# A change to a kernel

A Trainium2 kernel in raw Bass. Each change is traced through the code before it is run; then its result is given, and at the end why.

## The inputs

From the reference program:

~~~python
D_MODEL = 1024
BATCH = 1
SEQ = 1024
DEPTH = 1
CHUNK = 64
Q_BLOCK = 128
HEAD_DIM = 64
A_HEADS = 4
A_VDIM = 2 * HEAD_DIM
B_HEADS = 8
B_LEFT_CHUNKS = 8
B_BAND = (B_LEFT_CHUNKS + 1) * CHUNK
B_REL_CLIP = 128
C_HEADS = 8
T5_BUCKETS = 32
T5_MAX_DIST = 2048
N_BRANCH = 3
A_QK_W = A_HEADS * 2 * HEAD_DIM
A_V_W = A_HEADS * A_VDIM
B_W = B_HEADS * HEAD_DIM
C_W = C_HEADS * HEAD_DIM
IN_WIDTH = 2 * A_QK_W + A_V_W + 3 * B_W + 3 * C_W + C_HEADS + N_BRANCH * D_MODEL
D_FF = -(-8 * D_MODEL // (3 * 256)) * 256
RMS_EPS = 1e-6
NEG_INF = -1e30
kernel_name = "hybrid_gated_diff_band_forget_block"
_drawn_inputs = setup_inputs
def setup_inputs(seed: int = 0) -> dict:
    key = jax.random.key(seed)
    ks = jax.random.split(key, 20)
    f32 = jnp.float32
    nrm = lambda k, shape, s: jax.random.normal(k, shape, f32) * s
    return {
        "x": nrm(ks[0], (BATCH, SEQ, D_MODEL), 1.0),
        "norm_mix_g": 1.0 + nrm(ks[1], (DEPTH, D_MODEL), 0.05),
        "w_in": nrm(ks[2], (DEPTH, D_MODEL, IN_WIDTH), D_MODEL ** -0.5),
        "b_forget": jax.random.uniform(ks[3], (DEPTH, C_HEADS), f32, 2.0, 6.0),
        "diff_lambda": nrm(ks[4], (DEPTH, 4, HEAD_DIM), 0.1),
        "diff_subln_g": 1.0 + nrm(ks[5], (DEPTH, A_VDIM), 0.05),
        "t5_table": nrm(ks[6], (T5_BUCKETS, A_HEADS), 0.5),
        "b_rel_table": nrm(ks[7], (DEPTH, B_REL_CLIP + CHUNK, B_HEADS), 0.5),
        "w_br_a": nrm(ks[8], (DEPTH, A_V_W, D_MODEL), A_V_W ** -0.5),
        "w_br_b": nrm(ks[9], (DEPTH, B_W, D_MODEL), B_W ** -0.5),
        "w_br_c": nrm(ks[10], (DEPTH, C_W, D_MODEL), C_W ** -0.5),
        "w_out": nrm(ks[11], (DEPTH, D_MODEL, D_MODEL), D_MODEL ** -0.5),
        "norm_ffn_g": 1.0 + nrm(ks[12], (DEPTH, D_MODEL), 0.05),
        "w_gate_up": nrm(ks[13], (DEPTH, D_MODEL, 2 * D_FF), D_MODEL ** -0.5),
        "w_down": nrm(ks[14], (DEPTH, D_FF, D_MODEL), D_FF ** -0.5),
        "final_norm_g": 1.0 + nrm(ks[15], (D_MODEL,), 0.05),
    }
def setup_inputs(seed=0):
    import zlib
    import numpy as np
    out = dict(_drawn_inputs(seed))
    spreads = {}
    factors = {'diff_lambda': 50.801}
    for name, (base, spread) in spreads.items():
        noise = np.random.default_rng([zlib.crc32(name.encode()), seed]).standard_normal(out[name].shape)
        drawn = base * np.exp(spread * noise) if base else spread * noise
        out[name] = __import__('jax').numpy.asarray(drawn.astype(out[name].dtype))
    for name, factor in factors.items():
        out[name] = (out[name] * factor).astype(out[name].dtype)
    return out
~~~

## The kernel

This version passes the check below. Parts that the changes do not touch are left out, as marked.

~~~python
import math
from contextlib import ExitStack
import numpy as np
import concourse.bass as bass
from concourse import mybir
F32 = mybir.dt.float32
F32R = mybir.dt.float32r
ALU = mybir.AluOpType
ACT = mybir.ActivationFunctionType
AX = mybir.AxisListType
P = 128
D = 1024
# ... lines 13 to 33 left out
UNITS = 12
UPB = UNITS // N_BRANCH
STEPS = 16
# ... lines 37 to 58 left out
def turns_of(branch):
    return [s for s in range(STEPS) if branch > 0 or s % 2 == 1]
# ... lines 61 to 64 left out
UNIT_CHUNKS = [chunks_through(b, STEPS - 1) for b in range(N_BRANCH)]
# ... lines 66 to 88 left out
def counts(b, it, du):
# ... lines 90 to 92 left out
    return dict(unit=unit, local=local, step=STEPS * unit, chunks=chunks, outs=UNIT_OUTS * unit,
                banks=chunks + V_CHUNKS * unit)
def build(nc, x, norm_mix_g, w_in, b_forget, diff_lambda, diff_subln_g, t5_table, b_rel_table,
# ... lines 96 to 106 left out
    x_tiles = x[0].rearrange("(t p) d -> p t d", p=P)
    w_in_k = w_in[0].rearrange("(k p) n -> p k n", p=P)
    with ExitStack() as whole:
        sb = lambda name, shape, dt=F32: whole.enter_context(nc.sbuf_tensor(name, shape, dt))
        keep = dict(
            ident_r=sb("ident_r", [P, P], F32R),
            c_col=sb("c_col", [P, TT * C_HEADS]), neg_lam=sb("neg_lam", [P, 1]),
            gain_mix=sb("gain_mix", [P, KT]), gain_sub=sb("gain_sub", [P, 1]),
            gain_ffn=sb("gain_ffn", [P, KT]),
            h_hi=sb("h_hi", [P, KT, T], F32R), h_lo=sb("h_lo", [P, KT, T], F32R),
            bias=sb("bias", [P, 2, 2, T]),
            gate_first=sb("gate_first", [P, T]),
            w_raw=sb("w_raw", [P, 2, KT, P]),
            w_hi=sb("w_hi", [P, 2, KT, P], F32R), w_lo=sb("w_lo", [P, 2, KT, P], F32R),
        )
        keep["x_loaded"] = [whole.enter_context(nc.semaphore(f"x_loaded{t}")) for t in range(TT)]
        keep["heads_stored"] = whole.enter_context(nc.semaphore("heads_stored"))
        ps = whole.enter_context(nc.psum_tensor("ps", [P, 8 * HALF], F32))
        block_norm(nc, ps, keep, scratch, x_tiles, norm_mix_g, w_in_k, b_forget, diff_lambda,
                   diff_subln_g, t5_table, b_rel_table, norm_ffn_g, t5_onehot, rel_onehot)
        block_attention(nc, ps, keep, scratch, w_in_k, w_br_b)
        with ExitStack() as late:
            merged = late.enter_context(nc.sbuf_tensor("merged", [P, KT * T], F32))
            keep["act_hi"] = late.enter_context(nc.sbuf_tensor("act_hi", [P, BR_K, T], F32R))
            keep["act_lo"] = late.enter_context(nc.sbuf_tensor("act_lo", [P, BR_K, T], F32R))
            block_merge(nc, ps, keep, scratch, merged, w_in_k, (w_br_a, w_br_b, w_br_c), w_out)
            block_ffn(nc, ps, keep, merged, x_tiles, w_out, w_gate_up, w_down, final_norm_g, out)
def bank(ps, n, width=HALF, rows=P):
    return ps[0:rows, n * HALF:n * HALF + width]
def three_passes(nc, out, w_hi, w_lo, x_hi, x_lo, first, last):
    nc.tensor.matmul(out, w_hi, x_hi, start=first, stop=False)
    nc.tensor.matmul(out, w_hi, x_lo, start=False, stop=False)
    return nc.tensor.matmul(out, w_lo, x_hi, start=False, stop=last)
def block_norm(nc, ps, keep, scratch, x_tiles, norm_mix_g, w_in_k, b_forget, diff_lambda, diff_subln_g,
               t5_table, b_rel_table, norm_ffn_g, t5_onehot, rel_onehot):
    h_hi, h_lo = keep["h_hi"], keep["h_lo"]
    with ExitStack() as ctx:
        sb = lambda name, shape, dt=F32: ctx.enter_context(nc.sbuf_tensor(name, shape, dt))
        sem = lambda name: ctx.enter_context(nc.semaphore(name))
# ... lines 146 to 197 left out
        block = ctx.enter_context(nc.Block())
        @block.sync
        def _(sp):
# ... lines 201 to 210 left out
            def load_slab(w, part):
                sp.dma_start(keep["w_raw"][:, w % 2, :, :], w_in_k[:, :, part * BR_W:part * BR_W + P]).then_inc(slab_loaded[w], 16)
# ... lines 213 to 228 left out
            sp.dma_start(keep["w_raw"][:, 1, :, :], w_in_k[:, :, BR_W + P:BR_W + 2 * P]).then_inc(next_loaded, 16)
# ... lines 230 to 235 left out
        def _(pool):
# ... lines 237 to 248 left out
            for w in range(3):
                pool.wait_ge(slab_high, w + 1)
                for k in range(0, KT, LOW_K):
                    part = (slice(None), w % 2, slice(k, k + LOW_K))
                    last = nc.gpsimd.tensor_tensor(keep["w_lo"][part], keep["w_raw"][part], keep["w_hi"][part].bitcast(F32), ALU.subtract)
# ... lines 254 to 256 left out
        def _(act):
# ... lines 258 to 264 left out
            def scale(t):
                act.wait_ge(rstd_done, t // 4 + 1)
                nc.scalar.activation(x_all[:, t, :], x_all[:, t, :], ACT.Copy, scale=rstd[:, t:t + 1]).then_inc(scaled_act, 1)
            def h_high(g):
                half, k = divmod(g, KT)
                act.wait_ge(turned, g + 1)
                nc.scalar.activation(h_hi[:, k, half * HALF:(half + 1) * HALF], turn_bank(g), ACT.Copy,
                                     scale=keep["gain_mix"][:, k:k + 1]).then_inc(h_hi_done, 1)
            def slab_hi(w):
# ... lines 274 to 276 left out
                nc.scalar.activation(keep["w_hi"][:, w % 2, :, :], keep["w_raw"][:, w % 2, :, :], ACT.Copy).then_inc(slab_high, 1)
            def forget_low(half):
                act.wait_ge(logit, half + 1)
                nc.scalar.activation(z_low[:, half * HALF:(half + 1) * HALF], bank(ps, FORGET_BANK + half)[LOW_ROW:LOW_ROW + 8, :],
                                     ACT.Copy).then_inc(z_low_done, 1)
# ... lines 282 to 291 left out
            for raw, high, _ in tables:
                nc.scalar.activation(high, raw, ACT.Copy).then_inc(table_high, 1)
            act.wait_ge(small_loaded, 32)
            act.wait_ge(made, 4)
            nc.scalar.activation(wf_both[:, :, 0:8], wf[:, :, :], ACT.Copy).then_inc(wf_high, 1)
# ... lines 297 to 304 left out
            for n in range(len(a_cuts) + len(b_cuts)):
                dst, src = cut_out(n)
                act.wait_ge(vec_ready, n + 1)
                nc.scalar.activation(dst, src, ACT.Copy).then_inc(vec_out, 1)
# ... lines 309 to 325 left out
        def _(dve):
# ... lines 327 to 335 left out
            def stats(half):
# ... lines 337 to 343 left out
                dve.sem_inc(rstd_done, 1)
                for t in range(4 * half, 4 * half + 3):
                    nc.vector.tensor_scalar(x_all[:, t, :], x_all[:, t, :], rstd[:, t:t + 1], None, ALU.mult).then_inc(scaled, 1)
            def h_low(g):
# ... lines 348 to 350 left out
                nc.vector.scalar_tensor_tensor(out=h_lo[part], in0=turn_bank(g), scalar=keep["gain_mix"][:, k:k + 1],
                                               in1=h_hi[part].bitcast(F32), op0=ALU.mult, op1=ALU.subtract).then_inc(h_lo_done, 1)
# ... lines 353 to 360 left out
            for n, (raw, high, low) in enumerate(tables):
                dve.wait_ge(table_high, n + 1)
                nc.vector.tensor_tensor(low, raw, high.bitcast(F32), ALU.subtract).then_inc(table_low, 1)
# ... lines 364 to 369 left out
            nc.vector.tensor_tensor(wf_both[:, :, LOW_ROW:LOW_ROW + 8], wf[:, :, :], wf_both[:, :, 0:8].bitcast(F32), ALU.subtract).then_inc(wf_split, 1)
# ... lines 371 to 391 left out
            link(nc.vector.tensor_tensor(lam_dot[:, 0:1], lam_exp[:, 0:1], lam_exp[:, 1:2], ALU.subtract))
            link(nc.vector.tensor_scalar(keep["neg_lam"][:, :], lam_dot[:, 0:1], LAM_INIT, -1.0, ALU.add, ALU.mult))
            dve.wait_ge(log_done, 2)
            nc.vector.scalar_tensor_tensor(out=lf[:, :], in0=z[:, :], scalar=0.0, in1=lg[:, :], op0=ALU.min, op1=ALU.subtract).then_inc(lf_done, 1)
# ... lines 396 to 402 left out
        def _(pe):
# ... lines 404 to 446 left out
            def project(w, half):
                cols = slice(half * HALF, (half + 1) * HALF)
                pe.wait_ge(slab_low, w + 1)
                for k in range(KT):
                    last = three_passes(nc, bank(ps, 2 * w + half), keep["w_hi"][:, w, k, :], keep["w_lo"][:, w, k, :],
# ... lines 452 to 465 left out
            project(0, 0)
# ... lines 467 to 469 left out
            project(0, 1).then_inc(k_projected, 1)
            project(1, 0)
            project(1, 1)
# ... lines 473 to 483 left out
def block_attention(nc, ps, keep, scratch, w_in_k, w_br_b):
    h_hi, h_lo, ident = keep["h_hi"], keep["h_lo"], keep["ident_r"][:, :].bitcast(F32)
    with ExitStack() as ctx:
        sb = lambda name, shape, dt=F32: ctx.enter_context(nc.sbuf_tensor(name, shape, dt))
        sem = lambda name: ctx.enter_context(nc.semaphore(name))
# ... lines 489 to 493 left out
        w_raw, w_hi, w_lo = keep["w_raw"], keep["w_hi"], keep["w_lo"]
        with ExitStack() as first:
            sa = lambda name, shape, dt=F32: first.enter_context(nc.sbuf_tensor(name, shape, dt))
# ... lines 497 to 507 left out
        w_loaded = [sem("w_loaded0"), sem("w_loaded1")]
        w_hi_done, w_split = sem("w_hi_done"), sem("w_split")
# ... lines 510 to 546 left out
        LAST_SLAB = 3 * UNITS - 1
        block = ctx.enter_context(nc.Block())
        @block.sync
        def _(sp):
            def load_slab(w):
# ... lines 552 to 554 left out
                sp.wait_ge(w_split, w - 1)
                sp.dma_start(w_raw[:, w % 2, :, :], w_in_k[:, :, col:col + P]).then_inc(w_loaded[w % 2], 16)
# ... lines 557 to 582 left out
            sp.sem_inc(heads_stored, 16)
            sp.sem_inc(w_loaded[0], 32)
            sp.sem_inc(w_loaded[1], 32)
            load_bias(0)
            shift_k(0)
            for unit in range(UNITS):
# ... lines 589 to 598 left out
                elif unit + 2 == UNITS:
                    sp.wait_ge(w_split, LAST_SLAB)
                    sp.dma_start(w_raw[:, 0, :, :], w_in_k[:, :, GATE_COL + D:GATE_COL + D + P]).then_inc(w_loaded[0], 16)
                    sp.wait_ge(w_split, LAST_SLAB + 1)
                    sp.dma_start(w_raw[:, 1, 0:BR_K, :], w_br_b[0].rearrange("(k p) n -> p k n", p=P)[:, :, 0:P]).then_inc(w_loaded[1], 16)
                    sp.wait_ge(w_split, LAST_SLAB + 2)
                    sp.dma_start(w_raw[:, 0, :, :], w_in_k[:, :, GATE_COL + D + P:GATE_COL + D + 2 * P]).then_inc(w_loaded[0], 16)
# ... lines 606 to 609 left out
            sp.wait_ge(w_loaded[0], 8 * (LAST_SLAB + 1) + 32)
        @block.gpsimd
        def _(pool):
# ... lines 613 to 622 left out
            def split_lo(w, end=KT):
                pool.wait_ge(w_hi_done, w + 1)
                for k in range(0, end, LOW_K):
                    part = (slice(None), w % 2, slice(k, k + LOW_K))
                    last = nc.gpsimd.tensor_tensor(w_lo[part], w_raw[part], w_hi[part].bitcast(F32), ALU.subtract)
                last.then_inc(w_split, 1)
                pool.wait_ge(w_split, w + 1)
            pool.sem_inc(w_split, 3)
# ... lines 631 to 643 left out
            split_lo(LAST_SLAB + 1)
            split_lo(LAST_SLAB + 2, BR_K)
        @block.scalar
        def _(act):
            def split_hi(w, slot, pair):
                act.wait_ge(w_loaded[slot], 16 * pair + 16)
                nc.scalar.activation(w_hi[:, slot, :, :], w_raw[:, slot, :, :], ACT.Copy).then_inc(w_hi_done, 1)
            def project_out(unit, g, par):
                cols, src = slice((g % 2) * HALF, (g % 2 + 1) * HALF), proj_bank(unit, g)
                act.wait_ge(proj_ready, 6 * unit + (g + 1))
                if isinstance(unit, int) and unit == UNITS:
                    nc.scalar.activation(keep["gate_first"][:, cols], src, ACT.Copy).then_inc(proj_out, 1)
                elif g >= 4:
                    nc.scalar.activation(v_fm[:, cols], src, ACT.Copy).then_inc(proj_out, 1)
                elif g < 2:
                    nc.scalar.activation(k_st[0:HD, par, 0, cols], src[0:HD, :], ACT.Copy).then_inc(proj_hi, 1)
                    nc.scalar.activation(k_st[HD:P, par, 2, cols], src[HD:P, :], ACT.Copy).then_inc(proj_hi, 1)
                else:
                    nc.scalar.activation(q_st[0:HD, par, 0, cols], src[0:HD, :], ACT.Copy, scale=HD ** -0.5).then_inc(proj_hi, 1)
                    nc.scalar.activation(q_st[HD:P, par, 1, cols], src[HD:P, :], ACT.Copy, scale=HD ** -0.5).then_inc(proj_hi, 1)
            def v_hi(b, c, lc, par):
# ... lines 665 to 671 left out
                nc.scalar.activation(dst, src, ACT.Copy).then_inc(turned_hi, 1)
            def exp(b, c, s):
                n = tiles_of(b, place_of(b, s)[0])[1] * P
                if b == 2:
                    act.wait_ge(shift_ready, STEPS * (c["unit"] - 2 * UPB) + (s + 1))
# ... lines 677 to 682 left out
            def scale_probs(b, c, s):
                row = probs_of(b, s)[:, 0:tiles_of(b, place_of(b, s)[0])[1] * P]
                act.wait_ge(rinv_ready, UPB * UNIT_OUTS + STEPS * (c["unit"] - UPB) + (s + 1))
                nc.scalar.activation(row, row, ACT.Copy, scale=rinv[:, s % 4:s % 4 + 1]).then_inc(scaled[0], 1)
            def chunks_hi(b, c, s):
                done, tile = chunks_through(b, s - 1), 0
                i, m = place_of(b, s)
                for j, size in enumerate(chunks_of(b, i)):
                    lc = done + j
                    act.wait_ge(turned, c["banks"] + (V_CHUNKS + lc + 1))
                    if b == 0:
                        if lc >= 4:
                            act.wait_ge(pv_chunk, c["chunks"] + (lc - 3))
                        nc.scalar.activation(pta_hi[:, lc % 4, 0:size * P], turn_bank[lc % 2][:, 0:size * P], ACT.Copy).then_inc(turned_hi, 1)
                    else:
                        nc.scalar.activation(turned_place(ptb_hi, b, i, m, tile, size),
                                             turn_bank[lc % 2][:, 0:size * P].rearrange("p (t q) -> p t q", q=P),
                                             ACT.Copy).then_inc(turned_hi, 1)
                    tile += size
            def o_low_a(c, i):
                act.wait_ge(pv_chunk, c["chunks"] + chunks_through(0, 2 * i + 1))
                act.wait_ge(rinv_ready, c["outs"] + (i + 1))
                nc.scalar.activation(o_low[:, i % 2 * P:(i % 2 + 1) * P], pv_bank[:, P:2 * P], ACT.Copy,
                                     scale=rinv[:, 2 * (i % 4):2 * (i % 4) + 1]).then_inc(o_low_ready, 1)
            def o_low_bc(c, g):
                m = g % 2
                near, far = slice(m * HD, (m + 1) * HD), slice((1 - m) * HD, (2 - m) * HD)
                act.wait_ge(pv_group, GROUPS * (c["unit"] - UPB) + (g + 1))
                nc.scalar.activation(o_low[near, :], pv_half(g)[far, :], ACT.Copy).then_inc(o_low_ready, 1)
            def unit_body(b, it, du, last=False):
                c = counts(b, it, du)
                slab = 3 * (c["unit"] + 1)
                turns = turns_of(b)
                exp(b, c, 0)
                exp(b, c, 1)
                for lc in range(V_CHUNKS):
                    v_hi(b, c, lc, du)
                if b > 0:
                    scale_probs(b, c, 0)
# ... lines 722 to 727 stand in the diff
                        act.wait_ge(w_loaded[1], 8 * LAST_SLAB + 24)
                        nc.scalar.activation(w_hi[:, 1, 0:BR_K, :], w_raw[:, 1, 0:BR_K, :], ACT.Copy).then_inc(w_hi_done, 1)
                    if not last and s in SPLIT_AT[b]:
                        j = SPLIT_AT[b][s]
                        odd = 3 * (du + 1) + j
                        act.wait_ge(proj_ready, 2 * (slab + (j - 1)))
                        split_hi(slab + j, odd % 2, 6 * b + 3 * it + odd // 2)
                    if s >= 3 and s % 2 == 1:
                        if b == 0:
                            o_low_a(c, (s - 3) // 2)
                        else:
                            o_low_bc(c, (s - 3) // 2)
                    if s in turns:
                        chunks_hi(b, c, s)
                    if b > 0 and s % 2 == 1 and s + 1 < STEPS:
                        scale_probs(b, c, s + 1)
                    if s + 2 < STEPS:
                        exp(b, c, s + 2)
            act.sem_inc(w_hi_done, 3)
# ... lines 747 to 763 left out
        def _(dve):
            def project_low(unit, g, par):
# ... lines 766 to 769 left out
                if g < 2:
                    nc.vector.tensor_tensor(k_st[0:HD, par, 1, cols], src[0:HD, :],
                                            k_st[0:HD, par, 0, cols].bitcast(F32), ALU.subtract)
                    dve.wait_ge(proj_hi, 8 * unit + (2 * g + 2))
                    nc.vector.tensor_tensor(k_st[HD:P, par, 3, cols], src[HD:P, :],
                                            k_st[HD:P, par, 2, cols].bitcast(F32), ALU.subtract).then_inc(proj_out, 1)
                else:
                    nc.vector.scalar_tensor_tensor(out=q_st[HD:P, par, 0, cols], in0=src[0:HD, :], scalar=HD ** -0.5,
                                                   in1=q_st[0:HD, par, 0, cols].bitcast(F32), op0=ALU.mult, op1=ALU.subtract)
                    dve.wait_ge(proj_hi, 8 * unit + (2 * g + 2))
                    nc.vector.scalar_tensor_tensor(out=q_st[0:HD, par, 1, cols], in0=src[HD:P, :], scalar=HD ** -0.5,
                                                   in1=q_st[HD:P, par, 1, cols].bitcast(F32), op0=ALU.mult,
                                                   op1=ALU.subtract).then_inc(proj_out, 1)
            def v_low(b, c, lc, par):
# ... lines 784 to 791 left out
                nc.vector.tensor_tensor(lo, src, hi.bitcast(F32), ALU.subtract).then_inc(turned_out, 1)
            def read_scores(b, c, s):
# ... lines 794 to 801 left out
                if b < 2:
                    dve.sem_inc(scores_seen, 1)
# ... lines 804 to 808 left out
                if b == 2:
# ... lines 810 to 812 left out
                    nc.vector.tensor_scalar(shift[:, col], neg_max[:, col], c_q, c_q, ALU.subtract, ALU.add).then_inc(shift_ready, 1)
            def chunks_low(b, c, s):
                done, tile = chunks_through(b, s - 1), 0
                i, m = place_of(b, s)
                for j, size in enumerate(chunks_of(b, i)):
                    lc = done + j
                    dve.wait_ge(turned_hi, c["banks"] + (V_CHUNKS + lc + 1))
                    if b == 0:
                        nc.vector.tensor_tensor(pta_lo[:, lc % 4, 0:size * P], turn_bank[lc % 2][:, 0:size * P],
                                                pta_hi[:, lc % 4, 0:size * P].bitcast(F32), ALU.subtract).then_inc(turned_out, 1)
                    else:
                        nc.vector.tensor_tensor(turned_place(ptb_lo, b, i, m, tile, size),
                                                turn_bank[lc % 2][:, 0:size * P].rearrange("p (t q) -> p t q", q=P),
                                                turned_place(ptb_hi, b, i, m, tile, size).bitcast(F32),
                                                ALU.subtract).then_inc(turned_out, 1)
                    tile += size
            def scale_probs(b, c, s):
                turns = STEPS * (c["unit"] - UPB) + (s + 1)
# ... lines 831 to 864 left out
            def unit_body(b, it, du, project=True):
# ... lines 866 to 879 left out
                for s in range(STEPS + 2):
                    if b > 0 and project and s in EVAC_AT[b]:
                        project_low(c["unit"] + 1, EVAC_AT[b][s], 1 - du)
                    if s + 2 < STEPS:
                        read_scores(b, c, s + 2)
                    if b == 0 and s % 2 == 0 and s < STEPS:
                        mix_maps(c, s // 2)
                    if b > 0 and s + 1 < STEPS:
                        scale_probs(b, c, s + 1)
                    if s in turns:
                        chunks_low(b, c, s)
                    if b == 0 and s in EVAC_AT[b]:
                        project_low(c["unit"] + 1, EVAC_AT[b][s], 1 - du)
                    if s >= 3 and s % 2 == 1:
                        if b == 0:
# ... lines 895 to 900 stand in the diff
            nc.vector.tensor_copy(causal_r[:, :], mask_tile).then_inc(causal_done, 1)
            for b in range(2):
                with dve.Fori(0, UPB // 2) as it:
                    unit_body(b, it, 0)
                    unit_body(b, it, 1)
            unit_body(2, 0, 0)
            unit_body(2, 0, 1)
            unit_body(2, 1, 0)
            unit_body(2, 1, 1, project=False)
        @block.tensor
        def _(pe):
            def piece(unit, n, slot):
                g, part = divmod(n, GROUP_PIECES)
                j = g // 2
                cols = slice((g % 2) * HALF, (g % 2 + 1) * HALF)
                if part == 0 and g % 2 == 0:
                    pe.wait_ge(w_split, 3 * unit + (j + 1))
# ... lines 918 to 920 left out
                for k in range(PIECE_K * part, PIECE_K * (part + 1)):
                    last = three_passes(nc, proj_bank(unit, g), w_hi[:, slot, k, :], w_lo[:, slot, k, :],
# ... lines 923 to 925 left out
            def score(b, c, s, last):
# ... lines 927 to 935 left out
                if s == STEPS // 2 and not last:
# ... lines 937 to 955 left out
            def turn_probs(b, c, s):
# ... lines 957 to 961 left out
                else:
                    pe.wait_ge(scaled[s % 2], STEPS // 2 * (c["unit"] - UPB) + (s // 2 + 1))
# ... lines 964 to 1004 left out
            def unit_body(b, it, du, last=False):
# ... lines 1006 to 1021 left out
                for s in range(STEPS + 1):
                    if s + 2 < STEPS:
# ... lines 1024 to 1032 left out
            pe.sem_inc(proj_ready, 4)
# ... lines 1034 to 1043 left out
            unit_body(2, 1, 1, last=True)
def block_merge(nc, ps, keep, scratch, merged, w_in_k, w_br, w_out):
    h_hi, h_lo, ident = keep["h_hi"], keep["h_lo"], keep["ident_r"][:, :].bitcast(F32)
    with ExitStack() as ctx:
        sb = lambda name, shape, dt=F32: ctx.enter_context(nc.sbuf_tensor(name, shape, dt))
        sem = lambda name: ctx.enter_context(nc.semaphore(name))
        o_flat = keep["bias"].rearrange("p u m t -> p (u m t)")
        o_in = o_flat.rearrange("p (t f) -> p t f", t=TT)
        o_hi = [sb("o_hi", [P, BR_K, T], F32R), keep["act_hi"]]
        o_lo = [sb("o_lo", [P, BR_K, T], F32R), keep["act_lo"]]
        g_raw, g_hi, g_lo = (keep[n][:, 0, :, :] for n in ("w_raw", "w_hi", "w_lo"))
        b_raw, b_hi, b_lo = (keep[n][:, 1, 0:BR_K, :] for n in ("w_raw", "w_hi", "w_lo"))
        sig, prod = sb("gate_sigmoid", [P, 2, HALF]), sb("gated", [P, 2, HALF])
        o_tile = sb("heads_tile", [P, BR_W])
        sq = sb("sub_square", [P, 2, BR_W])
        ssq, mean, root, inv, tmp, rstd = (sb("sub_" + n, [P, TT * A_HEADS]) for n in ("ssq", "mean", "root", "inv", "tmp", "rstd"))
        b_rest_loaded, c_loaded, a_loaded = sem("b_heads_loaded"), sem("c_heads_loaded"), sem("a_heads_loaded")
        g_loaded, g_high, g_split = sem("gate_w_loaded"), sem("gate_w_hi"), sem("gate_w_split")
        b_loaded, b_high, b_split = sem("branch_w_loaded"), sem("branch_w_hi"), sem("branch_w_split")
        squared, ssq_done, mean_done, root_done = sem("sub_squared"), sem("sub_ssq"), sem("sub_mean"), sem("sub_root")
        chain = sem("merge_chain")
        out_loaded, out_high, out_low = sem("w_out_loaded"), sem("w_out_hi"), sem("w_out_lo")
        m_high, m_low = sem("merged_first_hi"), sem("merged_first_lo")
        staged, turned, o_hi_done, o_lo_done = sem("heads_staged"), sem("o_turned"), sem("o_hi_done"), sem("o_lo_done")
        gate_ready, branch_ready = sem("gate_ready"), sem("branch_ready")
        sig_done, gated, summed = sem("sig_done"), sem("gated_done"), sem("merge_summed")
        ORDER = (1, 2, 0)
        TURNS = TT
        LAST = N_BRANCH * KT - 1
        def over_tiles(eng, b, body):
            body(0, KT * b)
            if b == 0:
                body(1, 1)
            end = KT - 1 if b == N_BRANCH - 1 else KT
            with eng.Fori(2 if b == 0 else 1, end) as nt:
# ... lines 1079 to 1087 left out
        block = ctx.enter_context(nc.Block())
        @block.sync
        def _(sp):
# ... lines 1091 to 1100 left out
            for b in range(N_BRANCH):
                br = w_br[ORDER[b]][0].rearrange("(k p) n -> p k n", p=P)
                def slabs(nt, q):
                    if isinstance(q, int) and q <= 1:
                        sp.sem_inc(g_loaded, 16)
                    else:
                        if not isinstance(q, int):
                            sp.wait_ge(g_split, 1)
                        sp.wait_ge(g_split, q)
                        sp.dma_start(g_raw, w_in_k[:, :, bass.ds(nt * P + (GATE_COL + ORDER[b] * D), P)]).then_inc(g_loaded, 16)
                    if isinstance(q, int) and q == 0:
                        sp.sem_inc(b_loaded, 16)
# ... lines 1113 to 1126 left out
            for n, used in ((2, g_split), (3, b_split)):
                sp.wait_ge(used, LAST + 1)
                sp.dma_start(keep["w_raw"][:, n % 2, :, :].rearrange("p k n -> p (k n)"), out_w[n]).then_inc(out_loaded, 16)
            sp.wait_ge(out_loaded, 64)
        @block.scalar
        def _(act):
            def gate_hi(q):
                act.wait_ge(g_loaded, 16 * q + 16)
                if not isinstance(q, int) or q:
                    act.wait_ge(gate_ready, 2 * q)
                nc.scalar.activation(g_hi, g_raw, ACT.Copy).then_inc(g_high, 1)
            def part_high(b, t):
                if b == 0 and t == 2 * EARLY_UNITS:
                    act.wait_ge(b_rest_loaded, 16)
                if b == 1 and isinstance(t, int) and t == 0:
                    act.wait_ge(c_loaded, 16 * UPB)
                nc.scalar.activation(flat(o_hi[b])[:, bass.ds(t * HALF, HALF)], o_flat[:, bass.ds(t * HALF, HALF)],
                                     ACT.Copy).then_inc(o_hi_done, 1)
            def o_high(b, t):
                if ORDER[b] != 0:
                    part_high(b, t)
                    return
                act.wait_ge(turned, t + 1)
                nc.scalar.activation(o_hi[b % 2][:, :, bass.ds(t * P, P)], turn_view(t), ACT.Copy,
# ... lines 1151 to 1157 stand in the diff
                    o_high(b, TURNS - 1)
                if not isinstance(q, int) or q:
                    act.wait_ge(b_loaded, 16 * q + 16)
                    act.wait_ge(branch_ready, 2 * q)
                    nc.scalar.activation(b_hi, b_raw, ACT.Copy).then_inc(b_high, 1)
                if isinstance(q, int) and q == LAST:
                    act.wait_ge(summed, 2 * KT + 4)
                    act.wait_ge(out_loaded, 32)
                    for k in range(2):
                        nc.scalar.activation(keep["act_hi"][:, 2 + k, :], merged[:, k * T:(k + 1) * T], ACT.Copy).then_inc(m_high, 1)
                        nc.scalar.activation(keep["act_hi"][:, k, :], out_raw[k], ACT.Copy).then_inc(out_high, 1)
                for half in range(2):
                    act.wait_ge(gate_ready, 2 * q + (half + 1))
                    if not isinstance(q, int) or q:
                        act.wait_ge(gated, 2 * q + (half - 1))
                    src = keep["gate_first"][:, half * HALF:(half + 1) * HALF] if isinstance(q, int) and q == 0 else bank(ps, half)
                    nc.scalar.activation(sig[:, half, :], src, ACT.Sigmoid).then_inc(sig_done, 1)
                    if b == N_BRANCH - 1 and isinstance(nt, int) and nt == 0 and half == 0:
                        o_high(b, TURNS - 1)
                if b < N_BRANCH - 1 and not (isinstance(nt, int) and nt == 0):
                    o_high(b + 1, nt - 1)
                if not (isinstance(q, int) and q in (0, LAST)):
                    gate_hi(q + 1)
                if b == N_BRANCH - 2 and isinstance(nt, int):
                    act.wait_ge(a_loaded, 16)
                    for t in range(TT):
                        if t >= 2:
                            act.wait_ge(ssq_done, t - 1)
# ... lines 1186 to 1192 stand in the diff
        @block.vector
        def _(dve):
            chained = [0]
            def link(ins):
                chained[0] += 1
                ins.then_inc(chain, 1)
                dve.wait_ge(chain, chained[0])
            def gate_low(q):
                dve.wait_ge(g_high, q + 1)
                nc.vector.tensor_tensor(g_lo, g_raw, g_hi.bitcast(F32), ALU.subtract).then_inc(g_split, 1)
            def o_low(b, t):
                dve.wait_ge(o_hi_done, t + (TURNS * b + 1))
                if ORDER[b] != 0:
                    cols = bass.ds(t * HALF, HALF)
                    nc.vector.tensor_tensor(flat(o_lo[b])[:, cols], o_flat[:, cols], flat(o_hi[b])[:, cols].bitcast(F32),
                                            ALU.subtract).then_inc(o_lo_done, 1)
                    return
                part = o_lo[b % 2][:, :, bass.ds(t * P, P)]
                nc.vector.scalar_tensor_tensor(out=part, in0=turn_view(t), scalar=keep["gain_sub"][:, :],
                                               in1=o_hi[b % 2][:, :, bass.ds(t * P, P)].bitcast(F32),
                                               op0=ALU.mult, op1=ALU.subtract).then_inc(o_lo_done, 1)
            def norm_heads():
                for t in range(TT):
                    dve.wait_ge(squared, t + 1)
                    nc.vector.tensor_reduce(ssq[:, t * A_HEADS:(t + 1) * A_HEADS], sq[:, t % 2, :].rearrange("p (h f) -> p h f", f=P),
                                            AX.X, ALU.add).then_inc(ssq_done, 1)
                dve.wait_ge(ssq_done, TT)
                nc.vector.tensor_scalar(mean[:, :], ssq[:, :], 1.0 / P, EPS, ALU.mult, ALU.add).then_inc(mean_done, 1)
                dve.wait_ge(mean_done, 1)
                dve.wait_ge(root_done, 1)
                newton_rstd(nc, link, rstd[:, :], mean[:, :], root[:, :], inv[:, :], tmp[:, :])
            def stage(t):
                dve.wait_ge(turned, t)
                src = o_in[:, bass.ds(t, 1), :].rearrange("p t f -> p (t f)")
                split = lambda ap: ap.rearrange("p (h f) -> p h f", h=A_HEADS)
                gains = rstd[:, bass.ds(t * A_HEADS, A_HEADS)].rearrange("p (h f) -> p h f", f=1)
                nc.vector.tensor_tensor(split(o_tile[:, :]), split(src), gains.to_broadcast([P, A_HEADS, P]),
# ... lines 1230 to 1236 stand in the diff
                    o_low(b, TURNS - 1)
                if not isinstance(q, int) or q:
                    dve.wait_ge(b_high, q + 1)
                    nc.vector.tensor_tensor(b_lo, b_raw, b_hi.bitcast(F32), ALU.subtract).then_inc(b_split, 1)
                if b == N_BRANCH - 1 and isinstance(nt, int) and nt == 0:
                    o_low(b, TURNS - 1)
                if b < N_BRANCH - 1 and not (isinstance(nt, int) and nt == 0):
                    o_low(b + 1, nt - 1)
                if isinstance(q, int) and q == LAST:
                    split_first()
                elif not (isinstance(q, int) and q == 0):
                    gate_low(q + 1)
                for half in range(2):
# ... lines 1250 to 1253 left out
                                            ALU.mult).then_inc(gated, 1)
                    if b:
                        dve.wait_ge(gated, 2 * q + (half + 1))
                        nc.vector.tensor_tensor(dst, dst, prod[:, half, :], ALU.add).then_inc(summed, 1)
                if b == N_BRANCH - 2 and isinstance(nt, int):
                    norm_heads()
                if b == N_BRANCH - 2:
                    stage(nt)
            def split_first():
                for k in range(2):
                    dve.wait_ge(m_high, k + 1)
                    nc.vector.tensor_tensor(keep["act_lo"][:, 2 + k, :], merged[:, k * T:(k + 1) * T],
                                            keep["act_hi"][:, 2 + k, :].bitcast(F32), ALU.subtract).then_inc(m_low, 1)
# ... lines 1267 to 1273 stand in the diff
        @block.tensor
        def _(pe):
            def turn(t):
                pe.wait_ge(staged, t + 1)
                pe.wait_ge(o_lo_done, t + 2 * TURNS)
                for k in range(BR_K):
                    last = nc.tensor.transpose(turn_view(t)[:, k, :], o_tile[:, k * P:(k + 1) * P], ident[:, :])
                last.then_inc(turned, 1)
            def gate(q, halves=(0, 1)):
                pe.wait_ge(g_split, q + 1)
                for half in halves:
                    cols = slice(half * HALF, (half + 1) * HALF)
                    for k in range(KT):
# ... lines 1287 to 1289 left out
            def tile_body(b, nt, q):
                if isinstance(q, int) and q == 0:
                    pe.sem_inc(gate_ready, 2)
# ... lines 1293 to 1328 left out
def block_ffn(nc, ps, keep, merged, x_tiles, w_out, w_gate_up, w_down, final_norm_g, out):
# ... lines 1330 to 1334 left out
    with ExitStack() as ctx:
        sb = lambda name, shape, dt=F32: ctx.enter_context(nc.sbuf_tensor(name, shape, dt))
        sem = lambda name: ctx.enter_context(nc.semaphore(name))
        res = sb("residual", [P, TT, D])
        act_hi, act_lo = keep["act_hi"], keep["act_lo"]
        w_raw, gu_hi, gu_lo = (keep[n].rearrange("p s k n -> p s (k n)") for n in ("w_raw", "w_hi", "w_lo"))
        down_hi, down_lo = sb("w_down_hi", [P, 2, D], F32R), sb("w_down_lo", [P, 2, D], F32R)
        silu, hid = (keep["bias"][:, 0, m, :].rearrange("p (h t) -> p h t", h=2) for m in range(2))
        also = lambda name, shape, dt, begins: nc.alloc_sbuf_tensor_at(name, shape, dt, offset=begins)
# ... lines 1344 to 1356 left out
        w_loaded = [sem("wf_loaded0"), sem("wf_loaded1")]
        w_hi_done, w_split = sem("wf_hi_done"), sem("wf_split4")
# ... lines 1359 to 1379 left out
        w_hi = {kind: gu_hi[:, kind % 2, :] for kind in (G0, U0, G1, U1)}
        w_lo = {kind: gu_lo[:, kind % 2, :] for kind in (G0, U0, G1, U1)}
# ... lines 1382 to 1394 left out
        blocks = [keep[n].rearrange("p s k n -> p (s k n)") for n in ("w_hi", "w_lo")]
# ... lines 1396 to 1398 left out
        raw = {GATE_A: w_raw[:, 0, 0:HALF], GATE_B: w_raw[:, 0, HALF:D], "up_a": w_raw[:, 1, 0:HALF], UP_B: w_raw[:, 1, HALF:D]}
# ... lines 1400 to 1402 left out
        quarter = lambda whole, n: whole[:, n * 2 * D:(n + 1) * 2 * D].rearrange("p (k t) -> p k t", k=KH)
# ... lines 1404 to 1419 left out
        block = ctx.enter_context(nc.Block())
        @block.sync
        def _(sp):
            def load(kind, i, number, slot):
                sp.wait_ge(w_split, number - 1)
                col = (0 if kind in (G0, G1) else D_FF) + (P if kind in (G1, U1) else 0)
                dst = w_raw[:, slot, :].rearrange("p (k n) -> p k n", k=KT)
                sp.dma_start(dst, gate_w[:, :, bass.ds(2 * P * i + col, P)]).then_inc(w_loaded[slot], 16)
            def load_tile(i, j):
                before = PRODUCTS * (2 * i + (j - 3))
                if isinstance(i, int) and i == 1 and j == 0:
                    sp.wait_ge(w_split, SLABS_OUT + 3)
# ... lines 1432 to 1434 left out
                sp.dma_start(w_raw[:, 0, :].rearrange("p (k n) -> p k n", k=KT),
                             gate_w[:, :, bass.ds(2 * P * i + P * j, P)]).then_inc(gate_raw, 16)
                if isinstance(i, int) and i == 1 and j == 0:
                    sp.wait_ge(w_split, SLABS_OUT + 4)
                else:
                    sp.wait_ge(low, before + PRODUCTS)
                sp.dma_start(w_raw[:, 1, :].rearrange("p (k n) -> p k n", k=KT),
# ... lines 1442 to 1446 left out
            for number in range(SLABS_OUT):
                if number < 4:
                    sp.sem_inc(w_loaded[number % 2], 16)
                else:
                    sp.wait_ge(w_split, number - 1)
                    sp.dma_start(w_raw[:, number % 2, :], out_w[number]).then_inc(w_loaded[number % 2], 16)
# ... lines 1453 to 1479 left out
        def _(pool):
            def sums(i, j):
# ... lines 1482 to 1495 left out
                nc.gpsimd.tensor_tensor(raw[SUM_2], raw[SUM_1], raw[GATE_A], ALU.subtract).then_inc(summed, 1)
                if not first:
                    pool.wait_ge(product, PRODUCTS * (f - 1) + (SUM_3 + 1))
                nc.gpsimd.tensor_tensor(raw[SUM_3], raw[GATE_A], raw["up_a"], ALU.subtract).then_inc(summed, 1)
                pool.wait_ge(summed, 4 * f + 3)
                nc.gpsimd.tensor_tensor(raw[SUM_4], raw[GATE_B], raw[SUM_2], ALU.subtract).then_inc(summed, 1)
# ... lines 1502 to 1515 left out
        def _(act):
            def split_hi(slab):
                kind, i, number, raw, loads = slab
                act.wait_ge(w_loaded[raw], 16 * loads + 16)
                slot_free(act, kind)
                nc.scalar.activation(w_hi[kind], w_raw[:, raw, :], ACT.Copy).then_inc(w_hi_done, 1)
# ... lines 1522 to 1528 left out
            def hid_part(i, par, j):
                for half in range(2):
                    act.wait_ge(hid_done, 4 * i + (2 * j + half + 1))
                    nc.scalar.activation(act_hi[:, 2 * par + j, half * HALF:(half + 1) * HALF], hid[:, half, :], ACT.Copy).then_inc(hid_hi, 1)
# ... lines 1533 to 1536 left out
            act.sem_inc(w_hi_done, 2)
            act.sem_inc(m_hi, 2)
            for n in range(2, 2 * OUT_GROUPS):
                act.wait_ge(w_loaded[n % 2], 16 * (n // 2 + 1))
                if n >= 4:
                    act.wait_ge(down_ready, OUTS * (n // 2 - 1))
                nc.scalar.activation(out_slab(n)[0], w_raw[:, n % 2, :], ACT.Copy).then_inc(w_hi_done, 1)
                nc.scalar.activation(h_hi[:, n, :], merged[:, n * T:(n + 1) * T], ACT.Copy).then_inc(m_hi, 1)
# ... lines 1545 to 1559 left out
            def h_high(half):
                for k in range(KT):
                    g = half * KT + k
                    act.wait_ge(turned, g + 1)
                    nc.scalar.activation(h_hi[:, k, half * HALF:(half + 1) * HALF], turn_bank(g), ACT.Copy,
# ... lines 1565 to 1572 left out
            def t_hi(block, whole, sums_done, at):
                for part in range(T_PARTS):
                    k = slice(KH // T_PARTS * part, KH // T_PARTS * (part + 1))
                    act.wait_ge(sums_done, at[part])
                    nc.scalar.activation(block[0][:, k, :], whole[:, k, :], ACT.Copy).then_inc(t_high, 1)
            def w_high(i, j, n):
# ... lines 1579 to 1591 left out
                nc.scalar.activation(c_hi[n], raw[n], ACT.Copy).then_inc(high, 1)
            def d_hi(i):
                act.wait_ge(down_raw, 16 * i + 16)
                for k in range(2):
                    nc.scalar.activation(down_hi[:, k, :], down_lo_raw[:, k, :], ACT.Copy).then_inc(d_high, 1)
            def tile(i, j, last):
# ... lines 1598 to 1602 left out
                nc.scalar.activation(first_sum, bank(ps, 0), ACT.Copy).then_inc(first_out, 1)
# ... lines 1604 to 1610 left out
                nc.scalar.activation(act_hi[:, j, 0:HALF], last_sum, ACT.Copy).then_inc(hid_hi, 1)
# ... lines 1612 to 1615 left out
                nc.scalar.activation(act_hi[:, j, HALF:T], up_sum, ACT.Copy).then_inc(hid_hi, 1)
# ... lines 1617 to 1636 left out
            def final(t, number):
                act.wait_ge(gained, GAINED.index(t) + 1)
                act.wait_ge(rstd_done, number)
                nc.scalar.activation(res[:, t, :], res[:, t, :], ACT.Copy, scale=rstd[:, TT + t:TT + t + 1]).then_inc(act_final, 1)
# ... lines 1641 to 1661 left out
        def _(dve):
# ... lines 1663 to 1667 left out
            def split_lo(slab):
                kind, i, number, raw, _ = slab
                dve.wait_ge(w_hi_done, number + 1)
                nc.vector.tensor_tensor(w_lo[kind], w_raw[:, raw, :], w_hi[kind].bitcast(F32),
                                        ALU.subtract).then_inc(w_split, 1)
# ... lines 1673 to 1679 left out
            def hid_part(i, par, j):
# ... lines 1681 to 1687 left out
                for half in range(2):
# ... lines 1689 to 1691 left out
                    nc.vector.tensor_tensor(act_lo[:, 2 * par + j, cols], hid[:, half, :], act_hi[:, 2 * par + j, cols].bitcast(F32),
                                            ALU.subtract).then_inc(hid_lo, 1)
# ... lines 1694 to 1700 left out
            def h_low(half, ks):
                for k in ks:
# ... lines 1703 to 1705 left out
                    nc.vector.scalar_tensor_tensor(out=h_lo[part], in0=turn_bank(g), scalar=keep["gain_ffn"][:, k:k + 1],
                                                   in1=h_hi[part].bitcast(F32), op0=ALU.mult, op1=ALU.subtract).then_inc(h2_lo, 1)
# ... lines 1708 to 1713 left out
            dve.sem_inc(w_split, 2)
            dve.sem_inc(m_lo, 2)
            def split_out(n):
                dve.wait_ge(w_hi_done, n + 1)
                hi, lo = out_slab(n)
                nc.vector.tensor_tensor(lo, w_raw[:, n % 2, :], hi.bitcast(F32), ALU.subtract).then_inc(w_split, 1)
            def split_merged(n):
                dve.wait_ge(m_hi, n + 1)
                nc.vector.tensor_tensor(h_lo[:, n, :], merged[:, n * T:(n + 1) * T], h_hi[:, n, :].bitcast(F32),
                                        ALU.subtract).then_inc(m_lo, 1)
# ... lines 1724 to 1752 left out
            def combine(parts, part, base, whole, steps=None):
                k = slice(KH // T_PARTS * part, KH // T_PARTS * (part + 1))
                dst = whole[:, k, :]
                for n in range(len(parts) - 1) if steps is None else steps:
# ... lines 1757 to 1759 left out
                    nc.vector.tensor_tensor(dst, as_f32(parts[0][1][:, k, :]) if n == 0 else dst, as_f32(x[:, k, :]),
                                            ALU.add if sign else ALU.subtract).then_inc(t_sums, 1)
            def t_lo(block, whole, number, part):
                k = slice(KH // T_PARTS * part, KH // T_PARTS * (part + 1))
                dve.wait_ge(t_high, T_PARTS * number + part + 1)
                nc.vector.tensor_tensor(block[1][:, k, :], whole[:, k, :], block[0][:, k, :].bitcast(F32),
                                        ALU.subtract).then_inc(t_low, 1)
            def w_low(i, j, n):
# ... lines 1768 to 1771 left out
                nc.vector.tensor_tensor(c_lo[n], raw[n], c_hi[n].bitcast(F32),
                                        ALU.subtract).then_inc(low, 1)
            def d_lo(i):
                for k in range(2):
                    dve.wait_ge(d_high, 2 * i + (k + 1))
                    nc.vector.tensor_tensor(down_lo[:, k, :], down_lo_raw[:, k, :], down_hi[:, k, :].bitcast(F32),
                                            ALU.subtract).then_inc(d_low, 1)
            def tile(i, j, last):
# ... lines 1780 to 1810 left out
                nc.vector.tensor_tensor(act_lo[:, j, 0:HALF], last_sum, act_hi[:, j, 0:HALF].bitcast(F32), ALU.subtract).then_inc(hid_lo, 1)
# ... lines 1812 to 1817 left out
                nc.vector.tensor_tensor(act_lo[:, j, HALF:T], up_sum, act_hi[:, j, HALF:T].bitcast(F32), ALU.subtract).then_inc(hid_lo, 1)
# ... lines 1819 to 1841 left out
            dve.sem_inc(joined, GATE0_DONE - JOINS)
            hid_part(0, 0, 1)
            dve.wait_ge(hid_done, 4)
            dve.sem_inc(joined, 2 * JOINS - GATE0_DONE)
# ... lines 1846 to 1881 left out
            def end_stats(number, lo, hi):
# ... lines 1883 to 1885 left out
                dve.sem_inc(rstd_done, 1)
# ... lines 1887 to 1911 left out
        def _(pe):
# ... lines 1913 to 1957 left out
            def up(slab, base_bank, ready, halves=(0, 1)):
                kind, i, number, _, _ = slab
                j = 1 if kind in (G1, U1) else 0
                pe.wait_ge(w_split, number + 1)
                wh, wl = (w[kind].rearrange("p (k n) -> p k n", k=KT) for w in (w_hi, w_lo))
# ... lines 1963 to 1979 left out
            for kp in range(OUT_GROUPS):
                pe.wait_ge(w_split, 2 * kp + 2)
                pe.wait_ge(m_lo, 2 * kp + 2)
                ns = (2 * kp, 2 * kp + 1)
                if kp == 0:
                    pe.sem_inc(down_ready, OUTS_EARLY)
# ... lines 1986 to 2043 left out
~~~

## The check

Each version is built for the chip and then run in the instruction-level simulator with its race detector on. The run must end, and the outputs must be finite and agree with the reference within bounds. A version can fail by a data race, a semaphore race, a deadlock, NaN or inf, wrong values, a read of memory that it has not written, or a refusal by the build. The simulator fills memory that was never written with NaN and refuses most reads of bytes that still belong to an earlier tile.

## Change 1, to the kernel above

~~~diff
--- before.py
+++ after.py
@@ -722,6 +722,9 @@
                 for s in range(STEPS + 2):
                     if last and s in LAST_EVAC_AT:
                         project_out(UNITS, LAST_EVAC_AT[s], 0)
+                        if s == STEPS:
+                            act.wait_ge(w_loaded[0], 8 * (LAST_SLAB + 1) + 32)
+                            nc.scalar.activation(w_hi[:, 0, :, :], w_raw[:, 0, :, :], ACT.Copy).then_inc(w_hi_done, 1)
                     elif not last and s in EVAC_AT[b]:
                         project_out(c["unit"] + 1, EVAC_AT[b][s], 1 - du)
                     if last and s == 3:
@@ -895,6 +898,10 @@
                             o_out_a(c, (s - 3) // 2)
                         else:
                             o_out_bc(c, (s - 3) // 2)
+                    if not project and s == STEPS:
+                        dve.wait_ge(w_hi_done, LAST_SLAB + 4)
+                        nc.vector.tensor_tensor(w_lo[:, 0, :, :], w_raw[:, 0, :, :], w_hi[:, 0, :, :].bitcast(F32),
+                                                ALU.subtract).then_inc(w_split, 1)
             for g in range(4):
                 project_low(0, g, 0)
             dve.wait_ge(mask_made, 2)
@@ -1151,7 +1158,6 @@
                                      scale=keep["gain_sub"][:, :]).then_inc(o_hi_done, 1)
             def tile_body(b, nt, q):
                 if isinstance(q, int) and q == 0:
-                    gate_hi(1)
                     for t in range(TURNS):
                         o_high(0, t)
                 if b == N_BRANCH - 2 and isinstance(nt, int) and nt == 0:
@@ -1186,7 +1192,7 @@
                         nc.scalar.activation(sq[:, t % 2, :], o_in[:, t, :], ACT.Square).then_inc(squared, 1)
                     act.wait_ge(mean_done, 1)
                     nc.scalar.activation(root[:, :], mean[:, :], ACT.Sqrt).then_inc(root_done, 1)
-            act.sem_inc(g_high, 1)
+            act.sem_inc(g_high, 2)
             act.sem_inc(b_high, 1)
             for b in range(N_BRANCH):
                 over_tiles(act, b, lambda nt, q: tile_body(b, nt, q))
@@ -1230,7 +1236,6 @@
                                         ALU.mult).then_inc(staged, 1)
             def tile_body(b, nt, q):
                 if isinstance(q, int) and q == 0:
-                    gate_low(1)
                     for t in range(TURNS):
                         o_low(0, t)
                 if b == N_BRANCH - 2 and isinstance(nt, int) and nt == 0:
@@ -1267,7 +1272,7 @@
                     dve.wait_ge(out_high, k + 1)
                     nc.vector.tensor_tensor(keep["act_lo"][:, k, :], out_raw[k],
                                             keep["act_hi"][:, k, :].bitcast(F32), ALU.subtract).then_inc(out_low, 1)
-            dve.sem_inc(g_split, 1)
+            dve.sem_inc(g_split, 2)
             dve.sem_inc(b_split, 1)
             for b in range(N_BRANCH):
                 over_tiles(dve, b, lambda nt, q: tile_body(b, nt, q))
~~~

### Trace

1. The hunks, in order.
- ScalarE attention: inside the `LAST_EVAC_AT` branch of the last unit, at `s == STEPS`, a wait on `w_loaded[0]` and a copy `w_raw[:, 0]` to `w_hi[:, 0]`, with `w_hi_done` +1.
- VectorE attention: at `not project and s == STEPS`, a wait on `w_hi_done`, a subtract into `w_lo[:, 0]`, and `w_split` +1.
- ScalarE merge: `gate_hi(1)` removed.
- ScalarE merge: preset of `g_high` goes from 1 to 2.
- VectorE merge: `gate_low(1)` removed.
- VectorE merge: preset of `g_split` goes from 1 to 2.

2. Which data sits in `w_raw[:, 0]`? `LAST_SLAB` is 3*12-1 = 35. At unit 10, SP loads slab 36 (gate, `GATE_COL + D`), slab 37 (branch weights, slot 1) and slab 38 (`GATE_COL + D + P`, slot 0). Merge has `ORDER[0]` = 1, and its tile 1 needs column `1*P + GATE_COL + D`. Slab 38 is the right one.

3. Load counts. Slot 0 holds slabs 0, 2, ..., 38. The preset of 32 covers slabs 0 and 2. Slab 36 is the 19th load (304) and slab 38 the 20th (320). The new wait is 8*36+32 = 320, so the full load has landed. Slot 1 up to slab 37 is 19 loads, 304, and 8*35+24 = 304 agrees.

4. Can the new `w_hi[:, 0]` write overtake readers of slab 36? GpSimd reads it in `split_lo(LAST_SLAB + 1)`, whose increment makes `w_split` 37. SP waits for `LAST_SLAB + 2` = 37 before loading slab 38, and ScalarE waits for that load. GpSimd is therefore ordered. TensorE reads it for unit 12's gate halves; the preceding `project_out(UNITS, ..., 0)` waits for `proj_ready` 72+g+1. If step 16 evacuates g = 1, the wait is 74 and both halves are complete. The contents of `LAST_EVAC_AT` are in omitted lines. The nesting and the split into two halves are consistent with g = 1 there, but the printed lines do not prove it.

5. `w_hi_done` counts. The preset is 3; slabs 3 to 35 bring it to 36. Unit 10 has `slab` = 33, and a j of 3 gives slab 36 with odd = 6, slot 0, pair 12+3+3 = 18, wait 304. That makes 37. The copy at s = 3 of the last unit makes 38, and the new one makes 39. VectorE waits for `LAST_SLAB + 4` = 39. All increments come from ScalarE, so this threshold names the new copy.

6. Is the VectorE operation safe on data? It reads `w_raw[:, 0]` and `w_hi[:, 0]` after 39. The previous `w_lo[:, 0]` writer, GpSimd, is ordered through `w_split` 37, the DMA and ScalarE. TensorE's reads of it are ordered through `proj_ready`, subject to step 4. Both inputs are full 128-partition SBUF tensors, the output is F32R as in other subtracts, and 8*128 elements match on all three. GpSimd's slab 37 work uses slot 1, so no bytes collide.

7. Does a circular wait arise? ScalarE does the copy right after an evacuation at s = 16, before `o_low_bc(c, 7)` at s = 17. VectorE waits at the end of its s = 16, before its own last output group. SP issued the load during unit 10, which needs only slab 36's split. No printed link makes the s = 16 evacuation depend on VectorE's s = 17 work.

8. `w_split` counts and their owners. Before the change GpSimd alone raises it: preset 3, then 36 after slab 35, 37 after slab 36, 38 after slab 37. `split_lo` ends with `last.then_inc(w_split, 1)` and `pool.wait_ge(w_split, w + 1)`. For w = 37 that wait is for 38. The change adds a VectorE increment, intended as 39.

9. Is the VectorE increment ordered after GpSimd's 38th? VectorE waits for `w_hi_done` 39. ScalarE reaches 39 through `w_loaded[0]` 320, `proj_ready` and its own queue. `w_loaded[0]` 320 stems from SP's wait for `w_split` 37, which is slab 36. `proj_ready` for unit 12 stems from `pe.wait_ge(w_split, 3 * unit + (j + 1))` = 37, again slab 36. None of these visible waits asks for 38. Slab 37's GpSimd split needs `w_hi_done` 38, given at s = 3, but nothing printed waits for its end before s = 16.

10. The consequence by hand. Suppose GpSimd is slow on slab 37, with `w_split` at 37. VectorE finishes slab 38 and raises it to 38. GpSimd's `wait_ge(w_split, 38)` is then met by VectorE's increment while GpSimd's own last subtract is still running. The Trainium skill states that a GpSimd completion gates only what waits on its semaphore, so program order does not close this. On a usual schedule GpSimd has thirteen steps of slack and the values come out right, yet the wait can be met by either of two unordered increments. SP lines 606 to 609 and part of the queues are omitted; no printed line supplies the missing edge.

11. Merge side. SP gives `g_loaded` 16 for q = 0 and for q = 1, making 32. At q = 1 ScalarE calls `gate_hi(2)`, waiting for `g_loaded` 48 and `gate_ready` 4, so gate 1 has consumed `g_hi`. VectorE's `gate_low(2)` waits for `g_high` 3, which is preset 2 plus that copy. TensorE's `gate(1)` waits for `g_split` 2, now met by the preset, with data finished before this block. SP's load for q = 2 waits for `g_split` 2, and slab 38's raw data is no longer needed. Counts for later q are unchanged, and LAST still reaches 24.

12. Forecast. Data, load counts and the merge presets close, apart from the hidden evacuation table. What stays open is `w_split` with two unordered incrementing engines and GpSimd's wait for 38. It exists whatever the timing, and a detector based on order should report it before any value is compared. The expected result is a semaphore race.

Verdict before the run: it fails with a semaphore race (chance of passing: 27 in 100).

### Result

The version failed with a semaphore race.

~~~text
SemaphoreRace: DVE (I-4810) increments semaphore 156:w_split from 38 to 39 and is not ordered after Pool (I-8688)'s wait for it >= 38, which can be met by Pool (I-994) (incremented it to 38) and also by this update: on hardware the wait may pass after either.
~~~

## Trying a fix

Steps 9 and 10 found this fault. DVE (I-4810) is the added subtract, raising `w_split` from 38 to 39; Pool (I-8688) is the wait for 38 after slab 37, counted by Pool's (I-994). VectorE must wait for 38, `LAST_SLAB + 3`, before its subtract.

~~~diff
--- before.py
+++ after.py
@@ -901,4 +901,5 @@
                     if not project and s == STEPS:
                         dve.wait_ge(w_hi_done, LAST_SLAB + 4)
+                        dve.wait_ge(w_split, LAST_SLAB + 3)
                         nc.vector.tensor_tensor(w_lo[:, 0, :, :], w_raw[:, 0, :, :], w_hi[:, 0, :, :].bitcast(F32),
                                                 ALU.subtract).then_inc(w_split, 1)
~~~

The preset 3 and slabs 3 to 37 make 38 without VectorE, so its increment now follows every increment that GpSimd's wait counts. Slab 37 needs only ScalarE's copy at `s == 3` and its load, so no circular wait shows. The left-out `LAST_EVAC_AT` remains a risk: the slot 0 writes are safe if step 16 likely evacuates the second half. The merge presets count correctly, so a pass is expected. Chance of passing: 87 in 100.

The patched version passed the check.

The run confirms that the added wait orders VectorE's increment and that no circular wait arises in the simulator; the patched version was not run on a chip. The patch cures the fault. It gives up the overlap of VectorE's slab 38 subtract, and of its work after it, with GpSimd's slab 37 split. The forecast guessed at `LAST_EVAC_AT`; GpSimd's lines 631 to 643 are left out too.

## Why change 1 failed

An increment that a wait for at least a count did not count, and that could meet it in place of one that it counted, must be ordered after that wait, or after the increments that the wait counted. This follows from how such a wait is met, and the message applies it. Before the change only Pool raised `w_split` at this point, so its own queue kept the order.

On a chip, Pool could pass its final wait with slab 37's low part unfinished. Whether the merge would then read stale `w_lo[:, 1]` depends on what the exit of `nc.Block()` waits for, and on Pool losing about thirteen steps of slack (not run).

The trace in hindsight. The forecast was right. Steps 8 to 10 decided it. Steps 4 and 6 rested on the omitted `LAST_EVAC_AT`, and step 5 on the omitted `SPLIT_AT`; step 10 left SP's omitted lines open. The message confirms that no hidden edge orders the pair. The patched version keeps the early copy and subtract and the removed `gate_hi(1)` and `gate_low(1)`, so in the simulator the doubts about slot 0 reuse, a circular wait and the merge counts are settled.

To carry over. When a change adds an increment to an existing counting semaphore, for instance with work moved to another engine, list every wait on that semaphore, including an engine's wait for its own last increment. Check that the new increment is ordered after each wait that does not count it, or after the increments that this wait counts.
